# A change to a kernel

A Trainium2 kernel in Tile. Each change is traced through the code before it is run; then its result is given, and at the end why.

## The inputs

From the reference program:

~~~python
D_MODEL = 1024
BATCH = 1
SEQ = 512
DEPTH = 1
DEC_BATCH = 8
DEC_SEQ = 1
PAST_LEN = 4096
PAGE_SIZE = 128
POOL_WINDOWS = (2, 4, 8, 16)
N_POOL_GROUPS = len(POOL_WINDOWS)
POOL_GROUP_DIM = D_MODEL // 8
POOL_DIM = N_POOL_GROUPS * POOL_GROUP_DIM
POOL_STATE = max(POOL_WINDOWS) - 1
SSD_HEAD_DIM = 64
SSD_HEADS = D_MODEL // SSD_HEAD_DIM
SSD_DIM = SSD_HEADS * SSD_HEAD_DIM
SSD_GROUPS = 2
SSD_STATE = 128
SSD_CONV = 4
SSD_CHUNK = 128
CONV_DIM = SSD_DIM + 2 * SSD_GROUPS * SSD_STATE
MIX_DIM = POOL_DIM + SSD_DIM
IN_DIM = POOL_DIM + SSD_DIM + CONV_DIM + SSD_HEADS
FFN_DIM = 2816
EPS = 1e-6
kernel_name = "hymba_pool_ssd_macaron_step"
_drawn_inputs = setup_inputs
def setup_inputs(seed: int = 0) -> dict:
    key = jax.random.key(seed)
    ks = jax.random.split(key, 24)
    f32 = jnp.float32
    nrm = lambda k, shape, s: jax.random.normal(k, shape, f32) * s
    gain = lambda k, shape: 1.0 + 0.05 * jax.random.normal(k, shape, f32)
    dt0 = jnp.exp(jax.random.uniform(ks[13], (DEPTH, SSD_HEADS), f32,
                                     np.log(1e-3).astype(np.float32), np.log(1e-1).astype(np.float32)))
    return {
        "x_prompt": nrm(ks[0], (BATCH, SEQ, D_MODEL), 1.0),
        "x_sample": nrm(ks[1], (DEC_BATCH, DEC_SEQ, D_MODEL), 1.0),
        "state_pool": nrm(ks[2], (DEPTH, DEC_BATCH, POOL_STATE, POOL_DIM), 1.0),
        "state_conv": nrm(ks[3], (DEPTH, DEC_BATCH, SSD_CONV - 1, CONV_DIM), 1.0),
        "state_ssm": nrm(ks[4], (DEPTH, DEC_BATCH, SSD_HEADS, SSD_HEAD_DIM, SSD_STATE), 0.1),
        "ffn1_norm": gain(ks[5], (DEPTH, D_MODEL)),
        "ffn1_w_gate": nrm(ks[6], (DEPTH, D_MODEL, FFN_DIM), D_MODEL ** -0.5),
        "ffn1_w_up": nrm(ks[7], (DEPTH, D_MODEL, FFN_DIM), D_MODEL ** -0.5),
        "ffn1_w_down": nrm(ks[8], (DEPTH, FFN_DIM, D_MODEL), FFN_DIM ** -0.5),
        "mix_norm": gain(ks[9], (DEPTH, D_MODEL)),
        "w_in": nrm(ks[10], (DEPTH, D_MODEL, IN_DIM), D_MODEL ** -0.5),
        "w_pool": nrm(ks[11], (DEPTH, N_POOL_GROUPS, POOL_GROUP_DIM, POOL_GROUP_DIM), POOL_GROUP_DIM ** -0.5),
        "pool_scale": gain(ks[12], (DEPTH, POOL_DIM)),
        "conv_w": nrm(ks[14], (DEPTH, SSD_CONV, CONV_DIM), SSD_CONV ** -0.5),
        "conv_b": nrm(ks[15], (DEPTH, CONV_DIM), 0.01),
        "dt_bias": dt0 + jnp.log(-jnp.expm1(-dt0)),
        "a_log": jnp.log(jax.random.uniform(ks[16], (DEPTH, SSD_HEADS), f32, 1.0, 16.0)),
        "d_skip": gain(ks[17], (DEPTH, SSD_HEADS)),
        "ssd_norm": gain(ks[18], (DEPTH, SSD_DIM)),
        "w_out": nrm(ks[19], (DEPTH, MIX_DIM, D_MODEL), MIX_DIM ** -0.5),
        "ffn2_norm": gain(ks[20], (DEPTH, D_MODEL)),
        "ffn2_w_gate": nrm(ks[21], (DEPTH, D_MODEL, FFN_DIM), D_MODEL ** -0.5),
        "ffn2_w_up": nrm(ks[22], (DEPTH, D_MODEL, FFN_DIM), D_MODEL ** -0.5),
        "ffn2_w_down": nrm(ks[23], (DEPTH, FFN_DIM, D_MODEL), FFN_DIM ** -0.5),
        "final_norm": gain(jax.random.fold_in(key, 99), (D_MODEL,)),
    }
def setup_inputs(seed=0):
    import zlib
    import numpy as np
    out = dict(_drawn_inputs(seed))
    spreads = {}
    factors = {'pool_scale': 3.169, 'conv_b': 3.067, 'd_skip': 2.942, 'ffn2_norm': 3.977}
    for name, (base, spread) in spreads.items():
        noise = np.random.default_rng([zlib.crc32(name.encode()), seed]).standard_normal(out[name].shape)
        drawn = base * np.exp(spread * noise) if base else spread * noise
        out[name] = __import__('jax').numpy.asarray(drawn.astype(out[name].dtype))
    for name, factor in factors.items():
        out[name] = (out[name] * factor).astype(out[name].dtype)
    return out
~~~

## The kernel

This version passes the check below. Parts that the changes do not touch are left out, as marked.

~~~python
# ... lines 1 to 3 stand in the diff
import concourse.tile as tile
from concourse import mybir
from concourse._compat import with_exitstack
F32 = mybir.dt.float32
F32R = mybir.dt.float32r
AF = mybir.ActivationFunctionType
ALU = mybir.AluOpType
PSUM = bass.MemoryType.PSUM
DRAM = bass.MemoryType.DRAM
P = 128
D = 1024
SEQ = 512
NS = 8
NT = SEQ + NS
HB = NT // 2
HALVES = (slice(0, HB), slice(HB, NT))
KD = D // P
FFN = 2816
KF = FFN // P
EPS = 1e-6
NH = 16
CH = 128
NC = SEQ // CH
WINDOWS = (2, 4, 8, 16)
# ... lines 28 to 33 stand in the diff
CONV_PLAN = (
    "b0 b1 d0 b2 b3 x0 x1 v0 d1 x2 x3 d2 X0 p0 y0 c0 A0 p1 x4 m0 x5 B0 c1 p2 m1 A1 x6 c2 A2 B1 x7 X1 m2 A3"
)
GATE_PLAN = (
    "z0 B2 A4 z1 B3 p3 z2 B4 s2 z3 c3 A5 s2 z4 m3 B5 s2 A6 z5 e0 s2 G0 z6 A7 z7 B6 s2 o0 H0 s2 o1 B7 s2 o2 s2 G1 "
    "o3 g0 g1 H1 g2 g3"
# ... lines 40 to 44 left out
LP = SAMPLE_P + 16 * NS
# ... lines 46 to 51 left out
NVEC = _o
@with_exitstack
def tile_trunk_step(ctx: ExitStack, tc: tile.TileContext, ins: dict, outs: dict):
    nc = tc.nc
    def pool(name, side, **kw):
        return tc.alloc_tile_pool(name=name, bufs=1, side=side, reuse_waits="tile", **kw)
# ... lines 58 to 64 stand in the diff
        return ps[0].tile([P, 512], F32, tag="ps", name=name)
    vx = act.tile([P, NVEC + KD * NT], F32, tag="h", name="h")
    vec = vx[:, :NVEC]
    h = vx[:, NVEC:].rearrange("p (d t) -> p d t", d=KD)
    def v(name, i, n=P):
        return vec[:n, VEC[name] + i : VEC[name] + i + 1]
    ones = cst.tile([P, P], F32, tag="ones", name="ones")
# ... lines 72 to 74 left out
    def queued(*ins):
        stack = ExitStack()
        for i in ins:
            stack.enter_context(tc.issue_after(i))
        return stack
    def raw_pair(name):
        return wp.tile([P, 2, 1024], F32, tag="raw", bufs=2, name=f"raw_{name}")
    half, ends, added = [], [], []
    def raw_tile(name):
        if not half:
# ... lines 85 to 92 stand in the diff
        cast = nc.scalar.copy(h, src)
        with queued(*then):
            low = nc.vector.tensor_tensor(out=l, in0=src, in1=h.bitcast(F32), op=ALU.subtract)
        ends[:] = cast.ins, low.ins
        return hi, lo
    def load_unit(src, n, name, then=()):
        raw = raw_tile(name)[:, :n]
        nc.sync.dma_start(out=raw, in_=src)
        return split(raw, n, name, wp, 3, ("whi", "wlo"), then)
    def mm3(ps, whi, wlo, xhi, xlo, start, stop, pin=False, **kw):
        first = nc.tensor.matmul(ps, whi, xhi, start=start, stop=False, **kw)
        if pin:
            tc.keep_in_program_order(first)
        nc.tensor.matmul(ps, whi, xlo, start=False, stop=False, **kw)
        nc.tensor.matmul(ps, wlo, xhi, start=False, stop=stop, **kw)
    def ws(w, k, m=P):
        return w[:, k * m : (k + 1) * m]
# ... lines 110 to 116 left out
    def prep(nx, norm, d, hs, name):
        xh, xl, acc, _ = nx
        g = v(norm, d)
        nc.scalar.activation(out=xh[:, d, hs], in_=h[:, d, hs], func=AF.Copy, scale=g)
        nc.vector.scalar_tensor_tensor(out=xl[:, d, hs], in0=h[:, d, hs], scalar=g, in1=xh[:, d, hs].bitcast(F32),
                                       op0=ALU.mult, op1=ALU.subtract)
        sumsq(acc, d, hs, name)
    def sumsq(acc, d, hs, name):
        n = hs.stop - hs.start
        if d == 0:
            nc.scalar.activation(out=acc[:, hs], in_=h[:, d, hs], func=AF.Square)
        else:
# ... lines 129 to 139 stand in the diff
    def rstd(r, acc, hs, width, name, pin=False):
        ps = bank(f"psr_{name}")[:, : hs.stop - hs.start]
        for k, sq in enumerate(acc):
            mm = nc.tensor.matmul(ps, ones, sq, start=k == 0, stop=k == len(acc) - 1)
            if pin:
# ... lines 145 to 147 left out
        return root.ins, recip.ins
    def rstds(nx, name, pin=False):
        for b, hs in enumerate(HALVES):
            ends = rstd(nx[3], [nx[2][:, hs]], hs, D, f"{name}{b}", pin)
        return ends
# ... lines 153 to 188 stand in the diff
        def plain_load(self, f, j=None, us=(0, 1), queue=nc.sync):
            if f not in self.raw:
                self.raw[f] = raw_pair(f"{self.i}_{f}")
            src = ins[f"w{self.i}gu"]
            for u in us:
                if j is None:
                    nc.sync.dma_start(out=self.raw[f][:, u], in_=src[2 * f + u])
# ... lines 196 to 199 left out
        def plain(self, f, xg, j, us=(0, 1), pin=False):
            for u in us:
# ... lines 202 to 204 left out
                        bs = [ps[0].tile([P, 512], F32, tag="A", bufs=2, name=f"{n}{b}") for b in range(2)]
                    else:
                        t = ps[0].tile([P, 2, 512], F32, tag="BE", bufs=2, name=n)
                        bs = [t[:, 0], t[:, 1], t]
                    self.banks[f, u] = bs
                for q in range(2):
                    for b, slot in enumerate(((0, 1), (3, 2))):
                        mm = nc.tensor.matmul(self.banks[f, u][b][:, :HB], ws(self.raw[f][:, u], j + 4 * q),
                                              xg[:, slot[q]], start=j == q == 0, stop=j == 3 and q == 1,
                                              skip_group_check=True)
                        if pin and q == b == 0:
# ... lines 216 to 223 stand in the diff
                else:
# ... lines 225 to 257 stand in the diff
                queue.dma_start(out=s1[:, 0], in_=src[2 * f][:, :512])
                queue.dma_start(out=s1[:, 1], in_=src[2 * f + 1][:, 512:])
# ... lines 260 to 280 stand in the diff
                self.load(f, *self.behind.get(f, ((), (), False)))
                n = f"{self.i}_{f}"
                self.A[f] = ps[0].tile([P, 512], F32, tag="A", bufs=2, name=f"A{n}")
                self.BE[f] = ps[0].tile([P, 2, 512], F32, tag="BE", bufs=2, name=f"BE{n}")
                self.ac[f] = [self.wx.tile([P, 2, HB], F32, tag="ac", bufs=3, name=f"ac{n}_{q}") for q in range(2)]
            if p != 1 and 4 not in self.w[f]:
                self.quarter(f, self.held[f])
# ... lines 288 to 297 stand in the diff
            if keep is not None:
                nc.scalar.copy(keep, out[:, :HB])
# ... lines 300 to 318 stand in the diff
                hi = lo + n
                last = hi == KF
                for f in range(self.direct if c == 0 else lo + 1, hi if last else hi + 1):
                    self.step(f)
                if last:
                    self.product(KF - 1, 4)
                    with tc.high_priority():
                        self.close(KF - 1)
                    wd = before()
                else:
                    self.product(hi + 1, 1)
                    self.product(hi, 4)
                    self.close(hi)
                if last and wd is not None:
                    self.down_by_half(c, lo, last_chunk, wd)
                else:
                    self.down(c, lo, hi, last_chunk if last else None)
                lo = hi
# ... lines 337 to 348 left out
        def down(self, c, lo, hi, after):
            n = hi - lo
            banks, units = {}, {}
            def part(d, ks):
                if d not in units:
                    units[d] = load_unit(ins[f"w{self.i}d"][d, :, lo * P : hi * P], n * P, f"{self.i}d{d}_{c}")
                    banks[d] = ps[0].tile([P, 2, 512], F32, tag="BE", bufs=2, name=f"dn{self.i}_{d}_{c}")
                wh, wl = units[d]
                for b in range(2):
                    for k in ks:
# ... lines 359 to 365 stand in the diff
                                               op1=ALU.mult)
                if after is None:
                    nc.vector.tensor_tensor(out=hd, in0=t, in1=hd, op=ALU.add)
                    return
                for b, hs in enumerate(HALVES):
                    nc.vector.tensor_tensor(out=h[:, d, hs], in0=t[:, b], in1=h[:, d, hs], op=ALU.add)
                    after(d, b, hs)
            first = 0
            if after is not None:
                part(0, range(n - 1))
                part(1, range(n - 1))
                part(0, range(n - 1, n))
                done(0)
                part(1, range(n - 1, n))
                done(1)
                first = 2
            for d in range(first, KD):
                self.state_steps(c, d)
                part(d, range(n))
                if d == KD - 1 and self.i == 2 and c == 1:
                    self.behind[hi + 2] = (), tuple(ends), False
                done(d)
        def down_by_half(self, c, lo, after, wd):
            n = KF - lo
            banks, units = {}, []
            for d in range(KD):
                self.state_steps(c, d)
                src, name = ins[f"w{self.i}d"][d, :, lo * P :], f"{self.i}d{d}_{c}"
                raw = raw_tile(name)[:, : n * P]
                nc.sync.dma_start(out=raw, in_=src)
                if d < 4:
                    home = (wp, 3, ("whi", "wlo")) if d < 2 else (self.wx, 2, ("shi", "slo"))
                    units.append(split(raw, n * P, name, *home))
                    continue
                hi, lw = (wd.tile([P, n * P], F32R, tag=t, bufs=KD - 4, name=f"{t}_{name}") for t in ("dhi", "dlo"))
# ... lines 401 to 403 left out
            def part(d, b, ks):
                if (d, b) not in banks:
                    if b == 0 and d in (2, 3):
                        banks[d, b] = bank(f"dh{self.i}_{d}{b}")
                    elif d % 2:
                        banks[d, b] = ps[0].tile([P, 512], F32, tag="A", bufs=2, name=f"dh{self.i}_{d}{b}")
                    else:
                        t = ps[0].tile([P, 2, 512], F32, tag="BE", bufs=2, name=f"dh{self.i}_{d}{b}")
                        banks[d, b] = t[:, 0]
                wh, wl = units[d]
                for k in ks:
                    g = self.g[lo + k]
                    mm3(banks[d, b][:, :HB], ws(wh, k), ws(wl, k), g[:, 0, b], g[:, 1, b], k == 0, k == n - 1,
                        pin=b == 1 and k == 0 and d != 1)
            def done(d, b):
                hs = HALVES[b]
                t = self.wx.tile([P, 2, HB], F32, tag="tg", bufs=2, name=f"th{self.i}_{d}{b}")[:, 0]
# ... lines 421 to 424 left out
            for d in range(3):
                part(d, 0, range(n - 1))
            for b in range(2):
                for d in range(KD):
                    part(d, b, range(n - 1, n) if b == 0 and d < 3 else range(n))
                    done(d, b)
    def ffn_psum(name):
# ... lines 432 to 441 stand in the diff
    def x_load(d):
        q = slice(NVEC + d * NT if d else 0, NVEC + (d + 1) * NT)
        nc.sync.dma_start(out=vx[:, q], in_=ins["x"][:, q])
    for j in range(KD // 2):
        x_load(j)
        ffn1.plain_load(0, j, (0,), nc.sync if j else nc.scalar)
        ffn1.plain_load(0, j, (1,))
# ... lines 449 to 458 stand in the diff
                root, recip = ffn1.scales(pin=True)
        ffn1.plain(0, xg1[j], j, (0,), pin=last)
        ffn1.plain(0, xg1[j], j, (1,))
# ... lines 462 to 468 stand in the diff
            ffn1.keep(0, (0, 1))
        with queued(root):
            late.pop(0)()
        with queued(root, recip):
            late.pop()()
    for j in range(KD // 2):
        ffn1.plain(1, xg1[j], j, (1,))
    with tc.high_priority():
        ffn1.keep(1, (0,))
    with tc.high_priority():
        ffn1.behind[2] = ((ffn1.plain_out(0),),) * 2 + (True,)
    ffn1.plain_out(1)
    nx2, xa = [], []
    def before1():
        xt1.release()
        xa.append(pool("xa", "left"))
    def after1(d, b, hs):
# ... lines 486 to 495 stand in the diff
        ffn_psum("ppf2")
# ... lines 497 to 502 stand in the diff
            with tc.high_priority():
# ... lines 504 to 510 stand in the diff
        f2["ffn"].plain(0, f2[j], j)
        last = j == KD // 2 - 1
# ... lines 513 to 519 stand in the diff
    ps[0] = tc.alloc_tile_pool(name="ppm", bufs=8, space=PSUM, reuse_waits="tile")
    mixer(tc, ins, outs, dict(locals()))
    f2["xg"].release()
    xa[0].release()
    g2 = f2["ffn"].gp = pool("g2", "left")
    f2["st"] = pool("st2", "left")
    f2["ffn"].states = f2["states"](f2["st"])
# ... lines 527 to 531 left out
    last = act.tile([P, NT], F32, tag="acc", name="acc_last")
    res = []
    def before2():
        f2["xt"].release()
        f2["hg"] = pool("hg", "right")
        res.append(f2["hg"].tile([P, KD, NT], F32, tag="hg", name="hg"))
        res.append(f2["hg"].tile([P, NT], F32, tag="rl", name="r_last"))
        return f2["hg"]
    todo, late = [], []
    def after2(d, b, hs):
        hg = res[0]
# ... lines 543 to 546 left out
        if b and d >= KD - 2:
            late.append(tmp.tile([P, HB], F32, tag="ta", name=f"sq_last{d}"))
# ... lines 549 to 559 left out
    def finish(b, sqs):
        hs, hg, rl = HALVES[b], *res
        ps = bank(f"psl{b}")
        for k, sq in enumerate(sqs):
# ... lines 564 to 570 left out
        def out(d, n):
            tc.keep_in_program_order(
                nc.vector.tensor_tensor(out=hg[:, d : d + n, hs], in0=hg[:, d : d + n, hs],
                                        in1=rl[:, hs].unsqueeze(1).to_broadcast([P, n, HB]), op=ALU.mult))
            nc.sync.dma_start(out=outs["y"][:, d : d + n, hs], in_=hg[:, d : d + n, hs])
        todo.extend([lambda q=q: inverse(q) for q in quarters])
# ... lines 577 to 583 stand in the diff
    cst, act, wp, tmp, dr, pool = (e[x] for x in ("cst", "act", "wp", "tmp", "dr", "pool"))
    ones, queued, squared = e["ones"], e["queued"], tuple(e["added"])
    bank, load_unit, mm3, ws, v, rstd, rstds, vec, h, nx2, raw_tile, open_f2, fin, fill = (
        e[x] for x in ("bank", "load_unit", "mm3", "ws", "v", "rstd", "rstds", "vec", "h", "nx2", "raw_tile",
                       "open_f2", "fin", "fill"))
# ... lines 589 to 603 stand in the diff
    sconv = mp.tile([P, 12, NS, 3], F32, tag="sconv", name="sconv")
    nc.sync.dma_start(out=sconv, in_=ins["state_conv"])
    X = mp.tile([P, NX, NT], F32, tag="X", name="X")
    BC = mp.tile([P, 4, NT], F32, tag="BC", name="BC")
    npp = mp.tile([P, 4, PAST], F32, tag="npp", name="npp")
    ncp = mp.tile([P, 12, 3], F32, tag="ncp", name="ncp")
    def inproj(src, name):
        wh, wl = load_unit(src, D, f"in{name}", squared if name == "bc1" else ())
        bs = [bank(f"in{name}{b}") for b in range(2)]
        for b, hs in enumerate(HALVES):
            for k in range(KD):
                mm3(bs[b][:, :HB], ws(wh, k), ws(wl, k), xh[:, k, hs], xl[:, k, hs], k == 0, k == KD - 1)
        return bs
    def evac(bs, buf, off, soff, sstep):
        nb = SEQ - HB
        nc.vector.tensor_tensor(out=buf[:, off : off + HB], in0=bs[0][:, :HB], in1=r[:, :HB], op=ALU.mult)
        nc.vector.tensor_tensor(out=buf[:, off + HB : off + SEQ], in0=bs[1][:, :nb], in1=r[:, HB:SEQ], op=ALU.mult)
        nc.vector.tensor_tensor(out=buf[:, soff : soff + sstep * (NS - 1) + 1 : sstep], in0=bs[1][:, nb:HB],
# ... lines 622 to 628 stand in the diff
    dtb = [bank(f"dt{b}") for b in range(2)]
    for b, hs in enumerate(HALVES):
        for k in range(KD):
            if k:
                nc.tensor.matmul(dtb[b][:NH, :HB], w48[:, k, :NH], xl[:, k, hs], start=False, stop=False)
            nc.tensor.matmul(dtb[b][:48, :HB], w48[:, k], xh[:, k, hs], start=k == 0, stop=k == KD - 1)
# ... lines 635 to 644 left out
    def token_dt():
        ps = bank("psdv")
        for c in range(NC + 1):
            n = min(CH, NT - c * CH)
            nc.tensor.matmul(ps[:n, c * NH : (c + 1) * NH], dv[:, c * CH : c * CH + n], sel, start=True, stop=True)
        v_, e_, s_, q_ = (mp.tile(shp, F32, tag=f"dt{n}", name=f"dt_{n}") for n in "vesq")
        dt = tok[:, 0]
        nc.vector.memset(v_[:, NC], 0.0)
        nc.vector.tensor_tensor(out=v_[:, :NC], in0=ps[:, : NC * NH].rearrange("p (c h) -> p c h", c=NC),
                                in1=hv[:, 0:1].to_broadcast([P, NC, NH]), op=ALU.add)
# ... lines 655 to 661 stand in the diff
        nc.vector.tensor_tensor(out=s_, in0=s_, in1=e_, op=ALU.mult)
        nc.vector.tensor_tensor(out=q_, in0=s_, in1=s_, op=ALU.mult)
        nc.vector.tensor_scalar(out=e_, in0=q_, scalar1=2.0 / 17, scalar2=None, op0=ALU.mult)
        for c in (15, 13, 11, 9, 7, 5, 3):
            nc.vector.scalar_tensor_tensor(out=e_, in0=e_, scalar=2.0 / c, in1=q_, op0=ALU.add, op1=ALU.mult)
        nc.vector.scalar_tensor_tensor(out=e_, in0=e_, scalar=2.0, in1=s_, op0=ALU.add, op1=ALU.mult)
        nc.vector.scalar_tensor_tensor(out=dt, in0=v_, scalar=0.0, in1=e_, op0=ALU.max, op1=ALU.add)
# ... lines 669 to 672 left out
        ps = bank("psacs")
# ... lines 674 to 681 left out
        ps = bank("psah")
# ... lines 683 to 686 left out
    def conv(i, bs, dst):
        U = cv[0].tile([P, LP], F32, tag="cu", bufs=6, name=f"U{i}")
        A = cv[0].tile([P, LP], F32, tag="cu", bufs=6, name=f"A{i}")
# ... lines 690 to 705 left out
    cv, held, zbox = [None], {}, []
# ... lines 707 to 714 left out
    def pooling(g):
        w = WINDOWS[g]
        bs = inproj(ins["w_in"][12 + g], f"p{g}")
        if zbox:
            spare = zbox[0][:, 4:].rearrange("p a b -> p (a b)")
            homes = [spare[:, k * LP : (k + 1) * LP] for k in range(3)]
        else:
            homes = [cv[0].tile([P, LP], F32, tag="cu", bufs=6, name=f"PU{g}")]
# ... lines 723 to 728 left out
        while step < w:
# ... lines 730 to 733 left out
            lo = 2 * step - 1
            nc.gpsimd.tensor_tensor(out=nxt[:, lo:LP], in0=cur[:, lo:LP], in1=cur[:, lo - step : LP - step], op=ALU.add)
            cur, step = nxt, 2 * step
        first = slice(PAST, PAST + w - 1)
# ... lines 738 to 742 left out
        def centre():
# ... lines 744 to 746 left out
            for q, t in ((slice(PAST, PAST + SEQ), slice(0, SEQ)), (sx, slice(SEQ, NT))):
                nc.scalar.copy(catp[:, 0, g, t], cur[:, q])
                low = nc.vector.tensor_tensor(out=catp[:, 1, g, t], in0=cur[:, q], in1=catp[:, 0, g, t].bitcast(F32),
# ... lines 750 to 764 left out
    sbc = mp.tile([P, 2, NS], F32, tag="sbc", name="sbc")
    junk = act.tile([P, NT], F32, tag="acc", name="junk")[:, :P]
    scr_bc = dr.tile([NS, 512], F32, name="scr_bc")
    def rows_bc(b, a, g):
        return scr_bc.rearrange("b (a g n) -> b a g n", a=2, g=2)[b, a, g].unsqueeze(0).to_broadcast([P, P])
    def sample_decay():
        for j in range(2):
# ... lines 772 to 778 stand in the diff
    def sample_bc():
        bcs = bank("bcs")
        for j in range(4):
            nc.tensor.transpose(bcs[:NS, j * P : (j + 1) * P], BC[:, j, SEQ:NT], ident)
        bct = mp.tile([NS, 512], F32, tag="h0", bufs=4, name="bct")
        nc.scalar.copy(bct, bcs[:NS, :])
# ... lines 785 to 789 left out
    def sample_x(g):
        gs = slice(4 * g, 4 * g + 4)
# ... lines 792 to 803 left out
    def sample_y(g):
        gs = slice(4 * g, 4 * g + 4)
# ... lines 806 to 835 left out
    pair = {}
# ... lines 837 to 878 left out
        pair[c, g] = bt, xdt, xw, G, E, cd
# ... lines 880 to 907 left out
    def zproj(j):
        if not zbox:
            zbox.append(cv[0].tile([P, NX, NT], F32, tag="zs", name="zs"))
# ... lines 911 to 925 left out
    def gate(g):
        zs = zbox[0]
        gs = slice(4 * g, 4 * g + 4)
# ... lines 929 to 953 left out
        for _ in range(n):
# ... lines 955 to 1044 left out
def kernel(**inputs):
# ... lines 1046 to 1049 left out
    ins = {n[3:]: nc.dram_tensor(n, a.shape, mybir.dt.from_np(a.dtype), kind="ExternalInput").ap()
# ... lines 1051 to 1070 left out
~~~

## The check

Each version is built for the chip and then run in the instruction-level simulator with its race detector on. The run must end, and the outputs must be finite and agree with the reference within bounds. A version can fail by a data race, a semaphore race, a deadlock, NaN or inf, wrong values, a read of memory that it has not written, or a refusal by the build. The simulator fills memory that was never written with NaN and refuses most reads of bytes that still belong to an earlier tile. Tile gives a tile its slot at its first write; tiles of one tag take their slots in the order in which the code first writes them, while other ready work may be reordered; a deadlock over slots is found when the kernel is built. The race detector takes semaphore waits and drains, with what follows from them, as order. Queue order serves between TensorE's matmuls and transposes, except in the row-tile case below; on another engine it does not order a compute instruction's write after an earlier compute instruction's read, whatever the distance. It also counts as data races, when nothing orders them, two engines on one PSUM bank and 32-partition quadrant, reads included; two matmuls from different row tiles of one tiling mode into one bank and quadrant; and two Pool instructions in which different Q7 cores both read or both write the same 16 partitions, the cores being counted from each operand's start partition. A wait on an engine's compute instruction covers its earlier compute instructions. Most reads of SBUF or PSUM bytes last written under another tensor's name are refused, padding included.

## Change 1, to the kernel above

~~~diff
--- before.py
+++ after.py
@@ -1,3 +1,4 @@
+from collections import namedtuple
 from contextlib import ExitStack, nullcontext
 import numpy as np
 import concourse.bass as bass
@@ -28,6 +29,7 @@
 PAST = 15
 NX = 8
 CHUNKS = (8, 8, 6)
+QB = 1
 NG = 9
 ON_ACT = 4
 STATES = ((0, 1, 1, 1, 2, 1, 1, 1), (0, 1, 1, 1, 1, 0, 0, 0), (1, 0, 1, 0, 1, 0, 1, 0))
@@ -58,7 +60,7 @@
     cst = ctx.enter_context(tc.tile_pool(name="cst", bufs=1, side="left"))
     act = ctx.enter_context(tc.tile_pool(name="act", bufs=1, side="left"))
     wp = ctx.enter_context(tc.tile_pool(name="wp", bufs=3, side="right"))
-    tmp = ctx.enter_context(tc.tile_pool(name="tmp", bufs=3, side="right"))
+    tmp = ctx.enter_context(tc.tile_pool(name="tmp", bufs=2, side="right"))
     dr = ctx.enter_context(tc.tile_pool(name="dr", bufs=1, space=DRAM))
     ps = [None]
     def bank(name):
@@ -85,8 +87,14 @@
             t = raw_pair(name)
             half.extend([t[:, 1], t[:, 0]])
         return half.pop()
+    third = []
+    def weight_homes(n, name, hp, nb, tags):
+        if hp is wp:
+            third.insert(0, third.pop())
+            hp, nb, tags = third[0] or (wp, 2, tags)
+        return tuple(hp.tile([P, 1024], F32R, tag=t, bufs=nb, name=f"{t}_{name}")[:, :n] for t in tags)
     def split(src, n, name, hp, nb, tags, then=()):
-        hi, lo = (hp.tile([P, 1024], F32R, tag=t, bufs=nb, name=f"{t}_{name}")[:, :n] for t in tags)
+        hi, lo = weight_homes(n, name, hp, nb, tags)
         h, l = hi, lo
         if len(src.shape) == 3:
             h, l = (t.rearrange("p (j c) -> p j c", j=src.shape[1]) for t in (hi, lo))
@@ -129,11 +137,13 @@
             sq = tmp.tile([P, HB], F32, tag="ta", name=f"sq_{name}_{d}")
             nc.scalar.activation(out=sq[:, :n], in_=h[:, d, hs], func=AF.Square)
             added[:] = [nc.vector.tensor_tensor(out=acc[:, hs], in0=acc[:, hs], in1=sq[:, :n], op=ALU.add).ins]
-    def squares(nx, wx, d, name):
+    def squares(nx, wx, d, name, home=None):
         if d == 0:
             nc.scalar.activation(out=nx[2], in_=h[:, d], func=AF.Square)
             return
-        sq = wx.tile([P, 2, HB], F32, tag="tg", bufs=2, name=f"sq_{name}_{d}").rearrange("p b t -> p (b t)")
+        sq = home
+        if home is None:
+            sq = wx.tile([P, 2, HB], F32, tag="tg", bufs=2, name=f"sq_{name}_{d}").rearrange("p b t -> p (b t)")
         square = nc.scalar.activation(out=sq, in_=h[:, d], func=AF.Square)
         add = nc.vector.tensor_tensor(out=nx[2], in0=nx[2], in1=sq, op=ALU.add)
         return square.ins, add.ins
@@ -153,36 +163,43 @@
     def new_xt(xp, name):
         return (xp.tile([P, KD // 2, 7, HB], F32R, tag="xth", name=f"xth_{name}"),
                 xp.tile([P, KD // 2, 7, HB], F32R, tag="xtl", name=f"xtl_{name}"), *stat(name))
-    def scaled(gp, nb, norm, j, name, halves=False):
-        xg = gp.tile([P, 4, HB], F32, tag="g", bufs=nb, name=f"xg_{name}{j}")
+    def scaled(cell, norm, j, name, halves=False):
+        xg = cell(f"xg_{name}{j}")
         for d, out in ((j, xg[:, 0::3]), (j + KD // 2, xg[:, 1:3])):
             hd = h[:, d].rearrange("p (b t) -> p b t", b=2)
             for s in (slice(0, 1), slice(1, 2)) if halves else (slice(0, 2),):
                 nc.scalar.activation(out=out[:, s], in_=hd[:, s], func=AF.Copy, scale=v(norm, d))
         return xg
-    def prep_pair(nx, gp, nb, xg, j, name, late=None):
-        xth, xtl, _, _ = nx
-        xd = gp.tile([P, 4, HB], F32, tag="g", bufs=nb, name=f"xd_{name}{j}")
+    def sums4(xg, xd):
         nc.vector.tensor_tensor(out=xd[:, 0:2], in0=xg[:, 0::2], in1=xg[:, 3:4].to_broadcast([P, 2, HB]),
                                 op=ALU.subtract)
         nc.vector.scalar_tensor_tensor(out=xd[:, 2], in0=xd[:, 1], scalar=-1.0, in1=xg[:, 0], op0=ALU.mult,
                                        op1=ALU.subtract)
-        last = nc.vector.scalar_tensor_tensor(out=xd[:, 3], in0=xd[:, 2], scalar=-1.0, in1=xg[:, 1], op0=ALU.mult,
+        return nc.vector.scalar_tensor_tensor(out=xd[:, 3], in0=xd[:, 2], scalar=-1.0, in1=xg[:, 1], op0=ALU.mult,
                                               op1=ALU.subtract)
+    def part(hi, lo, s):
+        cast = nc.scalar.copy(hi, s)
+        low = nc.vector.tensor_tensor(out=lo, in0=s, in1=hi.bitcast(F32), op=ALU.subtract)
+        return cast.ins, low.ins
+    def prep_pair(nx, cell, xg, j, name, late=None):
+        xth, xtl, _, _ = nx
+        xd = cell(f"xd_{name}{j}")
+        last = sums4(xg, xd)
         def parts(s, t):
-            cast = nc.scalar.copy(xth[:, j, t], s)
-            low = nc.vector.tensor_tensor(out=xtl[:, j, t], in0=s, in1=xth[:, j, t].bitcast(F32), op=ALU.subtract)
-            return cast.ins, low.ins
+            return part(xth[:, j, t], xtl[:, j, t], s)
         parts(xg[:, 0:3], slice(0, 3))
         if late is not None:
             late.append(lambda: parts(xd, slice(3, 7)))
             return None
         return last.ins, *parts(xd, slice(3, 7))
+    Down = namedtuple("Down", "c d")
     class Ffn:
         def __init__(self, nx, i, wx, gp, direct):
             self.nx, self.i, self.wx, self.gp, self.direct = nx, i, wx, gp, direct
             self.states = None
-            self.held = {CHUNKS[0] + 1: None, CHUNKS[0] + CHUNKS[1] + 1: None}
+            self.folded = CHUNKS[0] + CHUNKS[1] if i == 1 else 0
+            self.held = {} if self.folded else {CHUNKS[0] + 1: None, CHUNKS[0] + CHUNKS[1] + 1: None}
+            self.raws, self.gs, self.few = {}, {}, []
             self.w, self.A, self.BE, self.ac, self.g, self.tg, self.raw, self.banks, self.behind, self.plain_kept = (
                 {} for _ in range(10)
             )
@@ -216,8 +233,8 @@
                             tc.keep_in_program_order(mm)
         def keep(self, f, us):
             for u in us:
-                tag, n = (("tg", 2), ("ac", 3))[u]
-                t = self.plain_kept[f, u] = self.wx.tile([P, 2, HB], F32, tag=tag, bufs=n, name=f"{tag}{self.i}_{f}")
+                t = self.plain_kept[f, u] = self.gate_home(f) if u == 0 else self.wx.tile(
+                    [P, 2, HB], F32, tag="ac", bufs=3, name=f"ac{self.i}_{f}")
                 bs = self.banks[f, u]
                 if len(bs) == 3:
                     copied = nc.scalar.copy(t, bs[2][:, :, :HB])
@@ -225,33 +242,79 @@
                     for b in range(2):
                         copied = nc.scalar.copy(t[:, b], bs[b][:, :HB])
             return copied.ins
+        def gate_home(self, f):
+            if not self.folded:
+                return self.wx.tile([P, 2, HB], F32, tag="tg", bufs=2, name=f"tg{self.i}_{f}")
+            if f % 2 == 0:
+                self.pair = self.wx.tile([P, 4, HB], F32, tag="gq", name=f"gq{self.i}_{f}")
+            return self.pair[:, 1:3] if f % 2 else self.pair[:, 0::3]
+        def new_gs(self, name):
+            return self.gp.tile([P, 2, 7, HB], F32R, tag="gs", bufs=4, name=name)
+        def cells(self, name):
+            t = self.new_gs(name).rearrange("p a s t -> p (a s) t")
+            return [t[:, 4 * k : 4 * k + 4] for k in (2, 1, 0)]
+        def keep_g(self, f, tg):
+            if f >= self.folded:
+                if self.folded:
+                    if not self.few:
+                        self.few = self.cells(f"g{self.i}_{f}")
+                    g = self.few.pop().rearrange("p (a b) t -> p a b t", a=2)
+                else:
+                    g = self.gp.tile([P, 2, 2, HB], F32R, tag="g", bufs=NG, name=f"g{self.i}_{f}")
+                self.g[f] = g
+                part(g[:, 0], g[:, 1], tg)
+                return
+            self.g[f] = tg
+            if f % 2:
+                gs = self.gs[f // 2] = self.new_gs(f"gs{f}")
+                xg, xd = self.pair, self.nx[2].rearrange("p (b t) -> p b t", b=2)
+                nc.vector.tensor_tensor(out=xd, in0=xg[:, 0::2], in1=xg[:, 3:4].to_broadcast([P, 2, HB]),
+                                        op=ALU.subtract)
+                nc.vector.scalar_tensor_tensor(out=xg[:, 3], in0=xd[:, 1], scalar=-1.0, in1=xg[:, 0], op0=ALU.mult,
+                                               op1=ALU.subtract)
+                part(gs[:, 0, 0:3], gs[:, 1, 0:3], xg[:, 0:3])
+                part(gs[:, 0, 3:5], gs[:, 1, 3:5], xd)
+                nc.vector.scalar_tensor_tensor(out=xg[:, 2], in0=xg[:, 3], scalar=-1.0, in1=xg[:, 1], op0=ALU.mult,
+                                               op1=ALU.subtract)
+                part(gs[:, 0, 5:7], gs[:, 1, 5:7], xg[:, 2:4])
         def plain_out(self, f):
             tg = self.plain_kept[f, 0]
-            g = self.g[f] = self.gp.tile([P, 2, 2, HB], F32R, tag="g", bufs=NG, name=f"g{self.i}_{f}")
             scaled = nc.vector.tensor_tensor(out=tg, in0=tg, in1=self.nx[3].rearrange("p (b t) -> p b t", b=2),
                                              op=ALU.mult)
             nc.scalar.activation(out=tg, in_=tg, func=AF.Silu)
             up = self.plain_kept[f, 1] if (f, 1) in self.plain_kept else self.banks[f, 1][2][:, :, :HB]
             nc.vector.scalar_tensor_tensor(out=tg, in0=up, scalar=-1.0, in1=tg, op0=ALU.mult, op1=ALU.mult)
-            nc.scalar.copy(g[:, 0], tg)
-            nc.vector.tensor_tensor(out=g[:, 1], in0=tg, in1=g[:, 0].bitcast(F32), op=ALU.subtract)
+            self.keep_g(f, tg)
             return scaled.ins
         def load(self, f, first, then, by_dma):
             i, wx, src = self.i, self.wx, ins[f"w{self.i}gu"]
             n = f"{i}_{f}"
             raw = raw_pair(n)
-            nc.sync.dma_start(out=raw[:, 0], in_=src[2 * f])
-            nc.sync.dma_start(out=raw[:, 1], in_=src[2 * f + 1])
+            if isinstance(f, int):
+                nc.sync.dma_start(out=raw[:, 0], in_=src[2 * f])
+                nc.sync.dma_start(out=raw[:, 1], in_=src[2 * f + 1])
+            else:
+                for u in range(2):
+                    lo = f.c * CHUNKS[0]
+                    nc.sync.dma_start(out=raw[:, u], in_=ins[f"w{i}d"][2 * f.d + u, :, lo * P : (lo + 8) * P])
             with queued(*first):
                 d1 = split(raw[:, 0], 1024, f"{n}a", wp, 3, ("whi", "wlo"))
             with queued(*then, *(ends if by_dma and i == 1 else ())):
                 self.sums(f, n, src, raw, d1, by_dma)
         def sums(self, f, n, src, raw, d1, by_dma):
             i, wx = self.i, self.wx
-            s1 = wx.tile([P, 2, 512], F32, tag="sw", bufs=2, name=f"s1_{n}")
-            s2 = wx.tile([P, 2, 512], F32, tag="sw", bufs=2, name=f"s2_{n}")
-            up0 = raw[:, 1, :512].unsqueeze(1).to_broadcast([P, 2, 512])
-            diag = bass.AP(up0.tensor, up0.offset - 1024, [up0.ap[0], (1536, 2), up0.ap[2]])
+            nb, tags = 2, ("shi", "slo")
+            s1 = wx.tile([P, 2, 512], F32, tag="sw", bufs=nb, name=f"s1_{n}")
+            s2 = wx.tile([P, 2, 512], F32, tag="sw", bufs=nb, name=f"s2_{n}")
+            if isinstance(f, int):
+                halves = [raw[:, u].rearrange("p (q c) -> p q c", q=2) for u in range(2)]
+                up0 = halves[1][:, 0].unsqueeze(1).to_broadcast([P, 2, 512])
+                diag = bass.AP(up0.tensor, up0.offset - 1024, [up0.ap[0], (1536, 2), up0.ap[2]])
+            else:
+                halves = [raw[:, u].rearrange("p (j q c) -> p q j c", q=2, c=P) for u in range(2)]
+                up0 = halves[1][:, 0].unsqueeze(1).to_broadcast([P, 2, 4, P])
+                diag = bass.AP(up0.tensor, up0.offset - 1024, [up0.ap[0], (1024 + P, 2), *up0.ap[2:]])
+                s1, s2 = (t.rearrange("p q (j c) -> p q j c", j=4) for t in (s1, s2))
             if by_dma:
                 low = src[2 * f + 1][:, :512].unsqueeze(1).to_broadcast([P, 2, 512])
                 queue = nc.sync if i == 1 else nc.gpsimd
@@ -260,21 +323,33 @@
                 nc.gpsimd.dma_start(out=s1, in_=low, accum_op=ALU.add)
             else:
                 nc.vector.tensor_tensor(out=s1, in0=diag, in1=up0, op=ALU.add)
-            nc.vector.tensor_tensor(out=s2[:, 0], in0=s1[:, 1], in1=raw[:, 0, :512], op=ALU.add)
-            nc.vector.tensor_tensor(out=s2[:, 1], in0=s2[:, 0], in1=raw[:, 0, 512:], op=ALU.add)
+            nc.vector.tensor_tensor(out=s2[:, 0], in0=s1[:, 1], in1=halves[0][:, 0], op=ALU.add)
+            nc.vector.tensor_tensor(out=s2[:, 1], in0=s2[:, 0], in1=halves[0][:, 1], op=ALU.add)
+            s1, s2 = (t.rearrange("p q c -> p (q c)" if len(t.shape) == 3 else "p q j c -> p (q j c)") for t in (s1, s2))
             with tc.high_priority() if by_dma else nullcontext():
-                e1 = split(s1.rearrange("p q c -> p (q c)"), 1024, f"{n}c", wx, 2, ("shi", "slo"))
-            e2 = split(s2.rearrange("p q c -> p (q c)"), 1024, f"{n}d", wx, 2, ("shi", "slo"))
+                e1 = split(s1, 1024, f"{n}c", wx, 2, tags)
+            e2 = split(s2, 1024, f"{n}d", wx, 2, tags)
             if f == 2:
                 self.behind[3] = tuple(ends), (), False
-            self.w[f] = {1: (d1, 0), 2: (d1, 4), 7: (e1, 0), 5: (e1, 4), 6: (e2, 0), 3: (e2, 4)}
+            first, second = (range(4), range(4, 8)) if isinstance(f, int) else (range(0, 8, 2), range(1, 8, 2))
+            self.w[f] = {1: (d1, first), 2: (d1, second), 7: (e1, range(4)), 5: (e1, range(4, 8)), 6: (e2, range(4)),
+                         3: (e2, range(4, 8))}
             if f in self.held:
                 self.held[f] = self.gp.tile([P, 512], F32, tag="held", name=f"held{n}")
                 nc.scalar.copy(self.held[f], raw[:, 1, 512:])
             else:
-                self.quarter(f, raw[:, 1, 512:])
+                self.quarter(f, halves[1][:, 1])
         def quarter(self, f, src):
-            self.w[f][4] = split(src, 512, f"{self.i}_{f}b", wp, 3, ("whi", "wlo")), 0
+            n = f"{self.i}_{f}b"
+            if self.folded:
+                hi, lo = (self.wx.tile([P, 512], F32R, tag=t, bufs=QB, name=f"{t}_{n}") for t in ("qhi", "qlo"))
+                h, l = hi, lo
+                if len(src.shape) == 3:
+                    h, l = (t.rearrange("p (j c) -> p j c", j=4) for t in (hi, lo))
+                part(h, l, src)
+                self.w[f][4] = (hi, lo), range(4)
+                return
+            self.w[f][4] = split(src, 512, n, wp, 3, ("whi", "wlo")), range(4)
         def product(self, f, p):
             js = range(KD // 2)
             if f not in self.A:
@@ -288,10 +363,14 @@
             slot, dst, opens = {1: (0, 0, True), 2: (1, 1, True), 5: (3, 2, True), 6: (5, 0, False),
                                 3: (2, 2, False), 7: (4, 0, False), 4: (6, 0, False)}[p]
             out = self.A[f] if dst == 0 else self.BE[f][:, dst - 1]
-            (whi, wlo), k0 = self.w[f][p]
+            (whi, wlo), k = self.w[f][p]
             xth, xtl = self.nx[:2]
             for j in js:
-                mm3(out[:, :HB], ws(whi, k0 + j), ws(wlo, k0 + j), xth[:, j, slot], xtl[:, j, slot], opens and j == 0,
+                if isinstance(f, int):
+                    x = xth[:, j, slot], xtl[:, j, slot]
+                else:
+                    x = (self.gs[f.c * CHUNKS[0] // 2 + j][:, q, {5: 6, 6: 5}.get(slot, slot)] for q in range(2))
+                mm3(out[:, :HB], ws(whi, k[j]), ws(wlo, k[j]), *x, opens and j == 0,
                     j == KD // 2 - 1, pin=j == 0 and (f, p) in ((2, 7), (3, 1)), skip_group_check=True)
             a, c = self.ac[f]
             keep = {1: a[:, 0], 6: a[:, 1], 7: c[:, 0], 5: c[:, 1]}.get(p)
@@ -300,19 +379,57 @@
             if p == 7:
                 nc.vector.tensor_tensor(out=c[:, 0], in0=c[:, 0], in1=c[:, 1], op=ALU.add)
         def gates(self, f):
-            tg = self.tg[f] = self.wx.tile([P, 2, HB], F32, tag="tg", bufs=2, name=f"tg{self.i}_{f}")
+            if not isinstance(f, int):
+                td = self.nx[2].rearrange("p (b t) -> p b t", b=2)
+                r = self.nx[3].rearrange("p (b t) -> p b t", b=2)
+                hd = h[:, 2 * f.d].rearrange("p (b t) -> p b t", b=2)
+                a, c = self.ac[f]
+                nc.vector.tensor_tensor(out=td, in0=self.BE[f][:, :, :HB], in1=a, op=ALU.add)
+                nc.vector.scalar_tensor_tensor(out=td, in0=td, scalar=-0.5, in1=r, op0=ALU.mult, op1=ALU.mult)
+                nc.vector.tensor_tensor(out=hd, in0=td, in1=hd, op=ALU.add)
+                nc.vector.scalar_tensor_tensor(out=c[:, 1], in0=c[:, 0], scalar=0.5, in1=r[:, 1], op0=ALU.mult,
+                                               op1=ALU.mult)
+                return
+            tg = self.tg[f] = self.gate_home(f)
             nc.vector.tensor_tensor(out=tg, in0=self.BE[f][:, :, :HB], in1=self.ac[f][0], op=ALU.add)
             nc.vector.tensor_tensor(out=tg, in0=tg, in1=self.nx[3].rearrange("p (b t) -> p b t", b=2), op=ALU.mult)
             nc.scalar.activation(out=tg, in_=tg, func=AF.Silu)
             nc.vector.tensor_tensor(out=tg[:, 1], in0=self.ac[f][1][:, 0], in1=tg[:, 1], op=ALU.mult)
         def close(self, f):
+            if not isinstance(f, int):
+                r = self.nx[3].rearrange("p (b t) -> p b t", b=2)
+                hd = h[:, 2 * f.d + 1].rearrange("p (b t) -> p b t", b=2)
+                c = self.ac[f][1]
+                nc.vector.scalar_tensor_tensor(out=c[:, 0], in0=self.A[f][:, :HB], scalar=0.5, in1=r[:, 0],
+                                               op0=ALU.mult, op1=ALU.mult)
+                nc.vector.tensor_tensor(out=hd, in0=c, in1=hd, op=ALU.add)
+                return
             tg = self.tg[f]
             nc.vector.tensor_tensor(out=tg[:, 0], in0=self.A[f][:, :HB], in1=tg[:, 0], op=ALU.mult)
-            g = self.g[f] = self.gp.tile([P, 2, 2, HB], F32R, tag="g", bufs=NG, name=f"g{self.i}_{f}")
-            nc.scalar.copy(g[:, 0], tg)
-            nc.vector.tensor_tensor(out=g[:, 1], in0=tg, in1=g[:, 0].bitcast(F32), op=ALU.subtract)
+            self.keep_g(f, tg)
         def scales(self, pin=False):
             return rstds(self.nx, f"f{self.i}", pin)
+        def stream(self, before, last_chunk):
+            tiles = []
+            for f in range(self.direct, KF):
+                tiles.append(f)
+                if f and f <= self.folded and f % CHUNKS[0] == 0:
+                    tiles.extend(Down(f // CHUNKS[0] - 1, d) for d in range(KD // 2))
+            prev = None
+            for t in tiles:
+                self.product(t, 1)
+                if prev is not None:
+                    self.product(prev, 4)
+                    self.close(prev)
+                for p in (2, 5, 6, 3, 7) if t in (2, KF - 1) else (5, 6, 3, 7, 2):
+                    self.product(t, p)
+                self.gates(t)
+                prev = t
+            self.product(KF - 1, 4)
+            with tc.high_priority():
+                self.close(KF - 1)
+            before()
+            self.down(len(CHUNKS) - 1, self.folded, KF, last_chunk)
         def rest(self, before, last_chunk):
             lo = 0
             for c, n in enumerate(CHUNKS):
@@ -359,7 +476,8 @@
                         g = self.g[lo + k]
                         mm3(banks[d][:, b, :HB], ws(wh, k), ws(wl, k), g[:, 0, b], g[:, 1, b], k == 0, k == n - 1)
             def done(d):
-                t = self.wx.tile([P, 2, HB], F32, tag="tg", bufs=2, name=f"td{self.i}_{d}_{c}")
+                tag, nb = ("ac", 3) if self.folded else ("tg", 2)
+                t = self.wx.tile([P, 2, HB], F32, tag=tag, bufs=nb, name=f"td{self.i}_{d}_{c}")
                 hd = h[:, d].rearrange("p (b t) -> p b t", b=2)
                 nc.vector.scalar_tensor_tensor(out=t, in0=banks[d][:, :, :HB], scalar=-0.5,
                                                in1=self.nx[3].rearrange("p (b t) -> p b t", b=2), op0=ALU.mult,
@@ -432,10 +550,15 @@
         ps[0] = tc.alloc_tile_pool(name=name, bufs=2, space=PSUM, reuse_waits="tile")
     xt1 = pool("xt1", "left")
     wx1, g1 = pool("wx1", "right"), pool("g1", "right")
+    third[:] = [None, None, (wx1, 2, ("shi", "slo"))]
     ffn_psum("ppf1")
     nx1 = new_xt(xt1, "f1")
     ffn1 = Ffn(nx1, 1, wx1, g1, 2)
     xg1, late = [], []
+    room = [*ffn1.cells("x2"), *ffn1.cells("x1"), *ffn1.cells("x0")]
+    sqs = [t.bitcast(F32).rearrange("p (a b) t -> p a (b t)", a=2) for t in ffn1.cells("sq")[:1]][0]
+    def cell1(name):
+        return room.pop().bitcast(F32)
     warm = bank("warm")
     for _ in range(8):
         nc.tensor.matmul(warm[:, :P], ones, ones, start=True, stop=True)
@@ -449,10 +572,10 @@
         x_load(j + KD // 2)
         ffn1.plain_load(1, j, (0,))
         with tc.high_priority():
-            xg1.append(scaled(g1, NG, "ffn1_norm", j, "f1", not j))
+            xg1.append(scaled(cell1, "ffn1_norm", j, "f1", not j))
         with tc.high_priority() if j else nullcontext():
             for d in (j, j + KD // 2):
-                squared = squares(nx1, wx1, d, "f1")
+                squared = squares(nx1, wx1, d, "f1", sqs[:, d % 4 % 2])
         last = j == KD // 2 - 1
         if last:
             with tc.high_priority():
@@ -462,7 +585,7 @@
         ffn1.plain(1, xg1[j], j, (0,))
         for k in ((0,), (1,), (), (2, 3))[j]:
             with queued(*squared) if k == 2 else nullcontext():
-                prep_pair(nx1, g1, NG, xg1[k], k, "f1", late if k > 1 else None)
+                prep_pair(nx1, cell1, xg1[k], k, "f1", late if k > 1 else None)
     ffn1.plain_load(1, us=(1,))
     with tc.high_priority():
         with queued(root):
@@ -486,10 +609,12 @@
         if not nx2:
             nx2.append(new_x(xa[0], "mx"))
         prep(nx2[0], "mix_norm", d, hs, f"mx{d}{b}")
-    ffn1.rest(before1, after1)
+    ffn1.stream(before1, after1)
     g1.release()
     wx1.release()
     ps[0].release()
+    w3 = pool("w3", "right")
+    third[:] = [(w3, 1, ("whi", "wlo")), None, None]
     f2 = {}
     def open_f2():
         ps[0].release()
@@ -497,6 +622,8 @@
         f2["wx"], f2["xt"] = pool("wx2", "right"), pool("xt2", "right")
         f2["xg"] = pool("xg2", "right")
         f2["ffn"] = Ffn(new_xt(f2["xt"], "f2"), 2, f2["wx"], None, 1)
+    def cell2(name):
+        return f2["xg"].tile([P, 4, HB], F32, tag="g", bufs=4, name=name)
     def fin(d, b, hs):
         nx = f2["ffn"].nx
         if b:
@@ -504,7 +631,7 @@
                 squares(nx, f2["wx"], d, "f2")
         j = d - KD // 2
         if j >= 0 and b:
-            f2[j] = scaled(f2["xg"], 4, "ffn2_norm", j, "f2")
+            f2[j] = scaled(cell2, "ffn2_norm", j, "f2")
     def fill(j):
         if not j:
             f2["ffn"].plain_load(0)
@@ -513,7 +640,7 @@
         if last:
             with tc.high_priority():
                 f2["ffn"].keep(0, (0,))
-        f2["ends"] = prep_pair(f2["ffn"].nx, f2["xg"], 4, f2[j], j, "f2")
+        f2["ends"] = prep_pair(f2["ffn"].nx, cell2, f2[j], j, "f2")
         if last:
             with tc.high_priority(), tc.issue_after(f2["ends"][1]):
                 f2["copied"] = f2["ffn"].keep(0, (1,))
@@ -577,7 +704,7 @@
         spans = [(1, 2), (3, 2), (5, 2), (7, 1)] if b else [(2, 2), (4, 2), (6, 2)]
         todo.extend([lambda s=s: out(*s) for s in [(0, 2 - b), *spans]])
     f2["ffn"].rest(before2, after2)
-    for p in (ps[0], f2["st"], g2, f2["hg"], f2["wx"]):
+    for p in (ps[0], f2["st"], g2, f2["hg"], f2["wx"], w3):
         p.release()
 def mixer(tc, ins, outs, e):
     nc = tc.nc
@@ -589,15 +716,15 @@
     xh, xl, _, r = nx2[0]
     xa = e["xa"][0]
     mp = pool("mx", "right")
-    ident = cst.tile([P, P], F32, tag="ident", name="ident")
+    ident = mp.tile([P, P], F32, tag="ident", name="ident")
     nc.sync.dma_start(out=ident, in_=ins["ident"])
-    tri = cst.tile([P, P], F32, tag="tri", name="tri")
+    tri = mp.tile([P, P], F32, tag="tri", name="tri")
     nc.sync.dma_start(out=tri, in_=ins["tri"])
-    sel = cst.tile([48, NH], F32, tag="sel", name="sel")
+    sel = mp.tile([48, NH], F32, tag="sel", name="sel")
     nc.sync.dma_start(out=sel, in_=ins["sel"])
-    rcnt = cst.tile([P, PAST], F32, tag="rcnt", name="rcnt")
+    rcnt = mp.tile([P, PAST], F32, tag="rcnt", name="rcnt")
     nc.sync.dma_start(out=rcnt, in_=ins["rcnt"])
-    hv = cst.tile([P, 2, NH], F32, tag="hv", name="hv")
+    hv = mp.tile([P, 2, NH], F32, tag="hv", name="hv")
     nc.sync.dma_start(out=hv, in_=ins["hv"])
     spool = mp.tile([P, 4, NS, PAST], F32, tag="spool", name="spool")
     nc.sync.dma_start(out=spool, in_=ins["state_pool"])
@@ -622,7 +749,7 @@
                                 in1=r[:, SEQ:NT], op=ALU.mult)
     wdt = raw_tile("dt")[:, : KD * NH].rearrange("p (k h) -> p k h", k=KD)
     nc.sync.dma_start(out=wdt, in_=ins["w_dt"])
-    w48 = wp.tile([P, 1024], F32R, tag="whi", name="w48")[:, : KD * 48].rearrange("p (k h) -> p k h", k=KD)
+    w48 = e["weight_homes"](1024, "w48", wp, 3, ("whi", "wlo"))[0][:, : KD * 48].rearrange("p (k h) -> p k h", k=KD)
     nc.gpsimd.memset(w48.bitcast(F32), 0.0)
     nc.scalar.copy(w48[:, :, :NH], wdt)
     nc.vector.tensor_tensor(out=w48[:, :, 32:48], in0=wdt, in1=w48[:, :, :NH].bitcast(F32), op=ALU.subtract)
@@ -655,7 +782,7 @@
         nc.vector.tensor_tensor(out=v_[:NS, NC], in0=ps[:NS, NC * NH : (NC + 1) * NH], in1=hv[:NS, 0], op=ALU.add)
         nc.scalar.activation(out=e_, in_=v_, func=AF.Abs)
         nc.scalar.activation(out=e_, in_=e_, func=AF.Exp, scale=-1.0)
-        am = cst.tile([P, NH], F32, tag="am", name="am")
+        am = mp.tile([P, NH], F32, tag="am", name="am")
         tc.keep_in_program_order(nc.scalar.activation(out=am, in_=hv[:, 1], func=AF.Exp))
         nc.vector.tensor_scalar(out=s_, in0=e_, scalar1=2.0, scalar2=None, op0=ALU.add)
         nc.vector.reciprocal(out=s_, in_=s_)
@@ -772,7 +899,7 @@
             nc.sync.dma_start(
                 out=sdt[64 * j : 64 * j + 64],
                 in_=scr_dt.rearrange("(q j) t -> j q t", j=2)[j].unsqueeze(0).to_broadcast([64, NX, NS]))
-        aexp = cst.tile([P, NX], F32, tag="aexp", name="aexp")
+        aexp = mp.tile([P, NX], F32, tag="aexp", name="aexp")
         tc.keep_in_program_order(nc.scalar.activation(out=aexp, in_=vec[:, VEC["a_log"] : VEC["a_log"] + NX], func=AF.Exp))
         nc.vector.tensor_tensor(out=sdec, in0=sdt, in1=aexp.unsqueeze(2).to_broadcast([P, NX, NS]), op=ALU.mult)
         nc.scalar.activation(out=sdec, in_=sdec, func=AF.Exp, scale=-1.0)
~~~

### Trace

1. Hunks in order.
- Import `namedtuple`; `QB = 1`.
- `tmp` bufs 3 to 2 (tag "ta").
- `third`, `weight_homes`: wp "whi"/"wlo" become 2 slots plus a rotating third home.
- `squares` takes `home`; `scaled` and `prep_pair` take `cell`; new `sums4`, `part`.
- `Ffn`: `folded` = 16 for i=1, no `held`; `gate_home` ("gq"), `new_gs` ("gs", 4 slots), `cells`, `keep_g` (uses `nx[2]` as scratch).
- `load`, `sums`, `quarter`, `product`, `gates`, `close`: a `Down` branch; "qhi"/"qlo", 1 slot.
- `stream` replaces `rest` for ffn1; `done` uses "ac".
- `third` set twice, pool `w3`; `room`, `sqs`, `cell1`, `cell2`.
- Mixer constants move from cst to mp; `w48` comes from `weight_homes`.

2. Does "gs" have enough slots at the start? `cells` is called for x2, x1, x0 and sq: four tiles, four slots. Each is [P,14,HB]; cells cover rows 8:12, 4:8, 0:4. Nine cells exist; `cell1` is called 4 times by `scaled` and 4 by `prep_pair`. Pops come from the end: xg0 takes x0 rows 0:4. First writes are x0, sq, then x1, x2. Eight of nine cells are taken, and the count suffices.

3. Does a later gs tile wait on a reader behind it? gs0 (f=1, `plain_out(1)`) needs one starting tile released; their readers are `plain` matmuls, `sums4`, `parts` and the adds of `squares`, none of which needs gs0. gs1..gs3 (f=3,5,7) take the other three slots. Tile order is 2..8, Down(0,0..3), 9..16, Down(1,0..3), 17..21. `Down(0,d)` reads `gs[0+j]`, j=0..3. gs4 is written at close(9), issued after product(10,1), behind every Down(0) matmul. `few` for f=16: close(16) is issued after product(Down(1,0),1), while gs4..7 fill all four slots and Down(1,0..3) still read them.

4. Does that deadlock? The cast `part(g[:,0], g[:,1], tg)` for f=16 waits for gs4's release, that is for Down(1,3)'s products. Those need ScalarE casts of weights and VectorE work. Tile may reorder other ready work, so the waiting cast alone blocks nothing. The source `tg` is `pair[:, 0::3]` of tile gq16, tag "gq", one slot. f=17 reuses the same `pair` and makes no new tile; gq18 is made at gates(18), after all Down(1). Down tiles use "ac", "A", "BE", "sw", "shi", "qhi", `nx[2]`, none held by the cast of g16; A16 is freed by the multiply in `close`. No cycle arises here. At f=8 the pair gq8 is written at gates(8) after gq6's reads in close(7), and it stays live through Down(0), which needs no "gq". f=16,17,18 use the first `few` tile, f=19,20,21 the second; slots are free after Down(1).

5. The "shi" rotation. `third` = [None, None, X]; each wp call does `insert(0, pop())`: call 1 gives X, calls 2 and 3 wp, call 4 X. In ffn1 only d1 goes through it before the final `down`, since `quarter` uses "qhi". For f=2: d1 takes shi slot 0, e1 slot 1, e2 needs slot 0. d1 is read by products 1 and 2; e2 by 6 and 3. For t=2 the order is 1, 2, 5, 6, 3, 7: product 2 precedes 6, so d1 frees in time.

6. Next X calls: call 4 is f=5 (f=3 call 2, f=4 call 3). For t=5 the order is 1, 5, 6, 3, 7, 2. d1(5) and e1(5) hold both "shi" slots. e2(5) needs d1's slot, freed only after product 2, or e1's, freed only after product 7. Can products 2 or 7 run before 6? Product 2 writes `BE[:,0]` and reads only d1. The banks: p2 goes to BE[:,0] (dst 1), p5 and p3 to BE[:,1]. Both are slices of one tile but different banks. p7 accumulates on `A` after p6 writes it: a write-after-write on the same bytes, so p7 follows p6. p2 has no data dependence on p6, and BE already has its slot from p5. If the scheduler may hoist p2, which is ready work, d1 frees and e2 proceeds. Reordering of ready work is allowed, and `pin` covers only (2,7) and (3,1). So p2 can be hoisted, and the cycle is not forced. The same holds at calls 7, 10, 13, and so on.

7. Final `down`: part(0), part(1) open together, n=6. d1 calls number 20+8 = 28, so down d=0 is call 29 (wp), d=1 call 30 (wp), d=2 call 31 (X). Two wp slots hold units 0 and 1. No shortage. In `down_by_half` d=0,1 take two of the rotation; with w3 one slot and wp two, three homes persist as before, though a rotating order is stricter than three free slots. `w48` makes an unwritten "wlo" tile, which takes no slot.

8. Scratch `nx[2]`. `rstds` reads it before `plain_out(1)` overwrites it; Tile tracks that read. `sqs[:, d % 4 % 2]` is written by Square before the add reads it.

9. Values in `keep_g`. Layout `pair`: 0 even half0, 3 even half1, 1 odd half0, 2 odd half1, as in `scaled`. The original slots: 0:3 = xg0..2; 3,4 = xg0−xg3, xg2−xg3; 5 = −xd1−xg0; 6 = −slot5−xg1. New code: xg3 := −xd1−xg0 (slot 5 value); after the 0:3 cast, xg2 := −xg3−xg1 (slot 6 value); gs 5:7 = (xg2, xg3), swapped, and `{5: 6, 6: 5}` undoes it. The even/odd weight columns match `range(0,8,2)` and `range(1,8,2)`; `diag` steps 1024+128 from raw0 q0 to raw1 q1, as in the int case.

10. Signs. `close` gives tg0 = A·silu and `gates` tg1 = c0·silu; `plain_out` uses −1·up; `done` uses −0.5. So stored g is negated: A and c0 carry minus the up product, BE+a plus the gate product. For Down, BE+a = W_even·g, times −0.5·r: agrees with `done`. A = −W_odd·g, times +0.5·r: agrees. c[:,1] is overwritten after the p7 add consumed it.

11. Operand types. `cell1` returns `.bitcast(F32)` views of an F32R tile; `plain` reads them as F32 in a matmul, and ScalarE writes them as F32. The Trainium skill does not say that this is refused. In `load`, `lo` is local; `self.behind.get(f, ...)` takes the tuple key.

12. Space. "gs" is 4×14×260×4 = 58240 B against "g" 9×4160 = 37440 plus held 2048; wp loses 8192, tmp 1040, "gq" 4160 replaces "tg" 4160, "qhi"/"qlo" add 4096. Net about +9.5 KiB less the moved constants; the total cannot be formed. `w3` is released after f2["wx"] on the right side.

13. Weighing. Values trace correctly. The "shi" ring is the tightest place: at f=5 progress depends on hoisting p2. One further check: p2 needs nothing from e2, but `gates` order and slots in "A" do not block it either. The riskiest access is the write of e2 at f=5, closed only by p2's independence through `dst` 1. Space and a slot cycle remain possible, neither certain. The forecast is a pass, with deadlock the main alternative.

Verdict before the run: it passes the check (chance of passing: 52 in 100).

### Result

The version deadlocked.

~~~text
DeadlockException: Deadlock detected!
Tile shi_1_5d_661 (needed by I-663, InstTensorCopy from kernel.py::101) is waiting for a slot of tag 'shi' of pool 'wx1' (bufs=2); all of that tag's slots are held by shi_1_5a_648, shi_1_5c_657.
Tile qhi_1_6b_787 (needed by I-789, InstTensorCopy from kernel.py::181) is waiting for a slot of tag 'qhi' of pool 'wx1' (bufs=1); all of that tag's slots are held by qhi_1_5b_665.
Tile raw_1_8_1022 (needed by I-1023, InstDMACopy from kernel.py::294) is waiting for a slot of tag 'raw' of pool 'wp' (bufs=2); all of that tag's slots are held by raw_1_6_767, raw_1_7_900.
Tile s2_1_6_775 (needed by I-777, InstTensorTensor from kernel.py::326) is waiting for a slot of tag 'sw' of pool 'wx1' (bufs=2); all of that tag's slots are held by s1_1_6_774, s2_1_5_653.
Tile A1_7_924 (needed by I-928, InstMatmult from kernel.py::111) is waiting for a slot of tag 'A' of pool 'ppf1' (bufs=2); all of that tag's slots are held by A1_5_669, A1_6_791.
If the tiles on a line above must be live at the same time, raise bufs= for their tag or give some of them another tag.
  line 1180, in kernel: with tile.TileContext(nc, schedule_with_timeline_sim=True) as tc:
~~~

## Trying a fix

The first line says that `shi_1_5d` cannot get a `shi` slot because `shi_1_5a` and `shi_1_5c` hold both. Every third `weight_homes` call lands in `wx1`, so `d1` of tile 5 joins `e1` and `e2` on that two-slot tag. For t=5, `stream` lists (5, 6, 3, 7, 2): product 6 needs `e2`, which needs a slot from `d1` or `e1`, whose last readers are products 2 and 7. Product 7 follows 6 on `A`, and 2 stands last. Step 6 saw this shortage but counted on hoisting product 2; the message shows `shi_1_5a` still held. The `qhi`, `sw`, `raw` and `A` lines follow from tile 5 standing still. A repair can place `d1`'s last read before `e2`'s first reader at every rotated tile, Down tiles included; a third `shi` slot would cost space.

~~~diff
--- before.py
+++ after.py
@@ -422,5 +422,5 @@
                     self.product(prev, 4)
                     self.close(prev)
-                for p in (2, 5, 6, 3, 7) if t in (2, KF - 1) else (5, 6, 3, 7, 2):
+                for p in (2, 5, 6, 3, 7):
                     self.product(t, p)
                 self.gates(t)
~~~

Product 2 now precedes everything that reads `e2`, so `shi_1_5a` is released with no help from hoisting; tile 2 already used this order and is not in the message. `BE` is then first written by product 2, after the gates two tiles earlier freed its slot, and its two banks keep separate groups. No space is added. A later slot cycle around `gs`, the `w3` rotation in the second half, or a value fault in the folded down product could still have been hidden. Chance of passing: 66 in 100.

The patched version deadlocked.

~~~text
DeadlockException: Deadlock detected!
Tile whi_2d2_0_8871 (needed by I-8873, InstTensorCopy from kernel.py::101) is waiting for a slot of tag 'whi' of pool 'w3' (bufs=1); all of that tag's slots are held by whi_2_9a_8674.
Tile raw_2d6_0_9169 (needed by I-9170, InstDMACopy from kernel.py::108) is waiting for a slot of tag 'raw' of pool 'wp' (bufs=2); all of that tag's slots are held by raw_2d2_0_8869, raw_2d4_0_9026.
If the tiles on a line above must be live at the same time, raise bufs= for their tag or give some of them another tag.
  line 1180, in kernel: with tile.TileContext(nc, schedule_with_timeline_sim=True) as tc:
~~~

### A second try, on top of the first

The first fault is gone: no line names pool `wx1` any more. Another that it hid now shows in the second block. `whi_2d2_0` wants the only `w3` slot, held by `whi_2_9a`. `rest` runs `product(hi + 1, 1)`, which loads 9a, and then `down`; product 2 of tile 9, the other reader of 9a, comes only after all eight down units. The original's three interchangeable slots let two turn while one stayed held. `weight_homes` instead returns to 9a's home on the third call: 9a in `w3`, d0 and d1 in `wp`, d2 in `w3`. `raw_2d6_0` only waits behind this. A repair must keep the held home out of the turn throughout `down`, wherever it lies: tile 17's first weights are held over the second `down` in the same way. The last `down` holds none.

~~~diff
--- before.py
+++ after.py
@@ -467,4 +467,5 @@
             n = hi - lo
             banks, units = {}, {}
+            kept = third.pop(0) if after is None else None
             def part(d, ks):
                 if d not in units:
@@ -504,4 +505,6 @@
                     self.behind[hi + 2] = (), tuple(ends), False
                 done(d)
+            if after is None:
+                third.insert(0, kept)
         def down_by_half(self, c, lo, after, wd):
             n = KF - lo
~~~

`third[0]` is the home just given to 9a or 17a. With it out, the eight units alternate over the two others, each freed by the unit two before. Put back at index 0 it comes up third, so 9b and 10a take the down units' homes and 10b takes 9a's, after product 2 of tile 9. No tile or space is added. What remains is a further fault not yet reached, such as a race or wrong values in the folded product, which only the simulator shows. Chance of passing: 75 in 100.

The patched version passed the check.

The run confirms that the build now orders the program, and that races and values pass in the simulator; it was not run on a chip. The patches cure both cycles with every rotated home kept. Given up is product 2's late place in `stream`. That product 2 of tile 9 comes after `down` rests on the left-out lines of `step`. No run tested the reinsertion at index 0 alone, so that place is not proven necessary. The second try's "A repair must keep the held home out of the turn" is too strict: a second slot for each tag of `w3` could also let `whi_2d2_0` in beside `whi_2_9a`, at a cost in space, but no run tried it.

## Why change 1 failed

Tiles of one tag that are live together must not outnumber its `bufs`, and the first message applies that rule to tile 5. It does not name what kept product 2 back; likely it is product 3, which needs `e2` and writes the same `BE` tile earlier in the code. That the cycle went once product 2 was moved fits this but does not prove it. Before the change, `d1` of ffn1 went to "whi"/"wlo" of `wp`, so of the tiles that `load` and `sums` make only `e1` and `e2` used "shi".

The second rule is that a strict turn over N homes is not N free slots. Its next tile waits for one named home even while another is free, so one long-lived tile in a home of one slot can stop the turn. `rest` keeps such a tile over each `down` that is not the last. Before the change, the tag had three slots in one pool, and a down unit could take whichever was free.

On a chip. The build stops while the instructions are being ordered, so no program exists and nothing reaches a chip.

The trace in hindsight. Step 6 counted three tiles for two slots at f=5 and then dismissed the cycle: "So p2 can be hoisted, and the cycle is not forced." Permission to reorder ready work was taken as a guarantee of the hoist, and two banks of one `BE` tile as proof that product 2 is free of product 3. Neither was shown, so deadlock should have led the forecast. Step 13 rested on the same unchecked independence.

Step 7 met the second fault and passed over it: "a rotating order is stricter than three free slots". It followed the turn through ffn1's last `down` but not through `rest` of ffn2, where `product(hi + 1, 1)` loads weights that stay live over eight down units. The patched version passes only with that mended too.

Step 12 added wrongly: 58240 − 37440 − 2048 − 8192 − 1040 + 4096 = 13616 B, about 13.3 KiB, not 9.5. Space was only a doubt there, and the patched version builds.

To carry over. When a change routes another tile into a tag, count the tiles of that tag that are live together in code order on each trip, including trips whose consumer order differs. If they exceed `bufs`, expect a deadlock unless a printed line whose work does not depend on the waiting tile frees a slot; a hoped-for reordering does not close the check. When free slots become a fixed turn, follow the turn past each tile that stays live longer than one round.
